# A change to a kernel

A Trainium2 kernel in Tile. Each change is traced through the code before it is run; then its result is given, and at the end why.

## The inputs

From the reference program:

~~~python
D_MODEL = 2048
BATCH = 1
SEQ = 256
DEPTH = 1
DEC_BATCH = 8
DEC_SEQ = 8
PAST_LEN = 2048
PAGE_SIZE = 128
D_SSM = D_MODEL // 2
SSM_GROUP = 16
N_SSM_GROUPS = D_SSM // SSM_GROUP
SSM_STATE = 64
D_CONV = D_MODEL // 2
CONV_WIDTH = 31
D_IN_PROJ = D_SSM + 2 * D_CONV + 2 * D_MODEL
N_EXPERT_GROUPS = 4
EXPERTS_PER_GROUP = 8
N_EXPERTS = N_EXPERT_GROUPS * EXPERTS_PER_GROUP
TOP_K_IN_GROUP = 2
D_EXPERT = D_MODEL // 8
ALPHA = (2 * DEPTH) ** 0.25
BETA = (8 * DEPTH) ** -0.25
LN_EPS = 1e-5
ADA_CHUNKS = 6
kernel_name = "gated_s5_conformer_hmoe_decoder_step"
_first_inputs = setup_inputs
_narrow_inputs = setup_inputs
~~~

The reference program's inputs, by name, type and shape:

~~~text
x_prompt: float32 [1, 256, 2048]
x_sample: float32 [8, 8, 2048]
c_prompt: float32 [1, 2048]
c_sample: float32 [8, 2048]
state_ssm_re: float32 [1, 8, 64, 64]
state_ssm_im: float32 [1, 8, 64, 64]
state_conv: float32 [1, 8, 30, 1024]
w_ada: float32 [1, 2048, 12288]
b_ada: float32 [1, 12288]
w_in: float32 [1, 2048, 7168]
ssm_a_re: float32 [1, 64, 64]
ssm_a_im: float32 [1, 64, 64]
ssm_log_dt: float32 [1, 64]
ssm_b_re: float32 [1, 64, 64, 16]
ssm_b_im: float32 [1, 64, 64, 16]
ssm_c_re: float32 [1, 64, 16, 64]
ssm_c_im: float32 [1, 64, 16, 64]
ssm_d: float32 [1, 1024]
w_s5_val: float32 [1, 1024, 2048]
w_s5_gate: float32 [1, 1024, 2048]
conv_w: float32 [1, 31, 1024]
conv_b: float32 [1, 1024]
conv_ln_g: float32 [1, 1024]
conv_ln_b: float32 [1, 1024]
w_conv_pw: float32 [1, 1024, 2048]
w_out: float32 [1, 2048, 2048]
ln1_g: float32 [1, 2048]
ln1_b: float32 [1, 2048]
moe_w_group: float32 [1, 2048, 4]
moe_b_group: float32 [1, 4]
moe_w_router: float32 [1, 2048, 32]
moe_b_router: float32 [1, 32]
moe_w_up: float32 [1, 32, 2048, 256]
moe_w_gate: float32 [1, 32, 2048, 256]
moe_w_down: float32 [1, 32, 256, 2048]
ln2_g: float32 [1, 2048]
ln2_b: float32 [1, 2048]
~~~

## The kernel

This version passes the check below. Parts that the changes do not touch are left out, as marked.

~~~python
import contextlib
import itertools
import math
import numpy as np
import concourse.bass as bass
import concourse.tile as tile
from concourse import mybir
F32 = mybir.dt.float32
F32R = mybir.dt.float32r
BF = mybir.dt.bfloat16
I32 = mybir.dt.int32
AF = mybir.ActivationFunctionType
OP = mybir.AluOpType
AX = mybir.AxisListType.X
PSUM = bass.MemoryType.PSUM
DRAM = bass.MemoryType.DRAM
D = 2048
KT = D // 128
# ... lines 19 to 21 left out
T = SEQ + NB * TS
# ... lines 23 to 25 left out
G = 64
# ... lines 27 to 31 left out
PW = PS + NB * PB + 2
# ... lines 33 to 58 left out
FINS = ORDER[-2 - 4:-2]
LATE = FINS[-2:]
GROUPS, TILES, RARE = [], [], []
# ... lines 62 to 124 left out
def build(tc, A, O):
    nc = tc.nc
    V, S, GP, PE, SY = nc.vector, nc.scalar, nc.gpsimd, nc.tensor, nc.sync
# ... lines 128 to 142 left out
    def acc():
        return pp.tile([128, 512], F32, name="acc", tag="acc", bufs=4)
# ... lines 145 to 150 left out
    def mm(out, l, r, a, b, skip=True):
        return PE.matmul(out, lhsT=l, rhs=r, start=a, stop=b, skip_group_check=skip)
    tt, ts, stt = V.tensor_tensor, V.tensor_scalar, V.scalar_tensor_tensor
    gt = GP.tensor_tensor
    kc = p0.tile([128, C_N], F32, name="kc")
    S.dma_start(out=kc, in_=A["kc"])
# ... lines 157 to 188 left out
    xt = [pr2.tile([128, D], F32, name=f"xt{i}", tag=("Wa", "Wb", "S")[i]) for i in range(3)]
# ... lines 190 to 196 left out
    S.activation(cN[:, 0:128], cN[:, 0:128], AF.Silu)
    S.activation(cN[:KT, 128:256], cN[:KT, 128:256], AF.Silu)
    ps = tpp()
# ... lines 200 to 205 left out
        S.dma_start(out=bn[:96, :128], in_=A["b_ada"][0].rearrange("(k p) -> k p", p=128))
        ps = tpp()
# ... lines 208 to 234 left out
        ps = pp.tile([128, 512], F32, name="adp", tag="adp", bufs=1)
# ... lines 236 to 257 left out
        tt(tmp, y, y, op=OP.mult)
        tt(tmp, tmp, v, op=OP.mult)
        ts(tmp, tmp, -0.5, 1.5, op0=OP.mult, op1=OP.add)
        tt(y, y, tmp, op=OP.mult)
# ... lines 262 to 264 left out
    def ln0():
        st = stg("st")
        mv = stg("mv")
        for i, (t0, n) in enumerate(TOK):
            for c in range(4):
                V.bn_stats(st[:n, 24 * i + 6 * c:24 * i + 6 * c + 6], xt[i][:n, 512 * c:512 * c + 512])
            V.bn_aggr(mv[:n, 2 * i:2 * i + 2], st[:n, 24 * i:24 * i + 24].rearrange("p (c s) -> p c s", s=6))
            rstd_(mv[:n, 2 * i + 1:2 * i + 2], mv[:n, 16 + i:17 + i], mv[:n, 8 + i:9 + i])
            ts(xt[i][:n], xt[i][:n], mv[:n, 2 * i:2 * i + 1], mv[:n, 8 + i:9 + i], op0=OP.subtract, op1=OP.mult)
            stt(mv[:n, 24 + i:25 + i], mv[:n, 2 * i + 1:2 * i + 2], ALPHA, mv[:n, 8 + i:9 + i],
# ... lines 275 to 282 left out
        ps = tpp()
# ... lines 284 to 300 left out
    def exp_(out, x, a, b, c):
# ... lines 302 to 304 left out
        stt(b, a, -0.693145751953125, x, op0=OP.mult, op1=OP.add)
        stt(b, a, -1.42860682030941723e-6, b, op0=OP.mult, op1=OP.add)
# ... lines 307 to 309 left out
        for f in (720, 120, 24, 6, 2, 1):
            stt(out, out, 1.0 / f, b, op0=OP.add, op1=OP.mult)
        ts(out, out, 1.0, None, op0=OP.add)
        tt(out, out, c.bitcast(F32), op=OP.mult)
    def s5_setup():
# ... lines 315 to 320 left out
        ps = tpp()
# ... lines 322 to 329 left out
        tt(w[4], dt_, are, op=OP.mult)
        exp_(mag, w[4], w[2], w[3], wi)
        tt(phi, dt_, aim, op=OP.mult)
# ... lines 333 to 335 left out
        tt(w[5], phi, ph.bitcast(F32), op=OP.subtract)
# ... lines 337 to 346 left out
        tt(n, a, b, op=OP.add)
# ... lines 348 to 354 left out
        for c in (c1, c2, c3):
            stt(a, n, -c, a, op0=OP.mult, op1=OP.add)
            yield 2200
        tt(a, a, b, op=OP.add)
# ... lines 359 to 362 left out
        stt(n, a, -1.0, a, op0=OP.mult, op1=OP.max)
# ... lines 364 to 373 left out
        tt(den, are, are, op=OP.mult)
        tt(t1, aim, aim, op=OP.mult)
        tt(den, den, t1, op=OP.add)
        V.reciprocal(den, den)
        tt(kre, abr, are, op=OP.mult)
        tt(t1, abi, aim, op=OP.mult)
        tt(kre, kre, t1, op=OP.add)
        tt(kre, kre, den, op=OP.mult)
        tt(kim, abi, are, op=OP.mult)
        tt(t1, abr, aim, op=OP.mult)
        tt(kim, kim, t1, op=OP.subtract)
        tt(kim, kim, den, op=OP.mult)
# ... lines 386 to 392 left out
        tt(bb, bN, kr, op=OP.mult)
        tt(t2, bN, ki, op=OP.mult)
# ... lines 395 to 401 left out
        for h in range(2):
            hs = slice(64 * h, 64 * h + 64)
# ... lines 404 to 406 left out
        for f2 in range(4):
# ... lines 408 to 410 left out
            bh, bl = (pr2.tile([128, 512], F32R, name=n, tag="pd", bufs=2) for n in ("bh", "bl"))
# ... lines 412 to 425 left out
        for r in range(2):
            for f4 in range(2):
# ... lines 428 to 431 left out
                for h in range(2):
                    hs = slice(64 * h, 64 * h + 64)
# ... lines 434 to 440 left out
        ps = tpp()
# ... lines 442 to 451 left out
        ps = tpp()
# ... lines 453 to 467 left out
    def gemm(wv, c0, nk, xh, xl, evac):
# ... lines 469 to 473 left out
        def prod(k0, hi, lo):
            if not pss:
                pss.extend(acc() for _ in range(2))
# ... lines 477 to 486 left out
    class Side:
        def __init__(self, *g):
            self.g, self.debt = list(g), 0.0
        def give(self, ns):
            self.debt += ns
            while self.g and self.debt > 0:
                c = next(self.g[0], None)
                if c is None:
# ... lines 495 to 502 left out
    first = [acc() for _ in range(4)] + [s5p() for _ in range(2)]
# ... lines 504 to 514 left out
        ps = tpp()
# ... lines 516 to 525 left out
    for q in range(4):
        for i, _ in enumerate(ada_set([D + 512 * q, 512 * q])):
# ... lines 528 to 545 left out
    def ev_us(j, ps):
# ... lines 547 to 549 left out
        S.dma_start(out=us_d[j], in_=uf)
        S.copy(uh, ps)
        tt(ul, ps, uh.bitcast(F32), op=OP.subtract)
        for x, part in enumerate((uh, ul)):
            sp_ = GP.dma_start(out=u_d[x, j], in_=part)
        if j == 7:
            with tc.issue_after(sp_.ins):
                for h in range(2):
                    GP.dma_start(out=xT_d[8 * h:8 * h + 8].rearrange("k p t -> p k t"), in_=xnT[h])
                GP.dma_start(out=O["conv_s"][0, :, 0:CW - 1 - TS], in_=A["state_conv"][0, :, TS:CW - 1])
# ... lines 560 to 563 left out
    def ev_ua(j, ps):
# ... lines 565 to 567 left out
        pd = pds[c] = pr2.tile([128, PW], F32, name="pd", tag="pd", bufs=2)
        GP.dma_start(out=pd[:4 * (CW - 1), 32:288].rearrange("p (i c) -> p i c", i=2), in_=sc[:, :, 128 * c:128 * c + 128])
    def ev_ub(j, ps):
# ... lines 571 to 573 left out
        a, pd = uca.pop(c), pds.pop(c)
        tt(a[:, :T], a[:, :T], s[:, :T], op=OP.mult)
        def tail():
            ps_ = pd[:, PS:PS + NB * PB].rearrange("p (b t) -> p b t", b=NB)
            tp = tpp()
            for i in range(2):
                PE.transpose(tp[:, 120 * i:120 * i + 120], pd[:120, 32 + 128 * i:160 + 128 * i], ident[:120, :120])
            S.copy(ps_[:, :, 0:CW - 1], tp[:, :240].rearrange("p (b t) -> p b t", b=NB))
            S.copy(ps_[:, :, CW - 1:], a[:, SEQ:T].rearrange("p (b t) -> p b t", b=NB))
            S.copy(pd[:, CW - 1:PS], a[:, :SEQ])
            GP.memset(pd[:, 0:CW - 1], 0.0)
            GP.memset(pd[:, PW - 2:], 0.0)
            GP.dma_start(out=up_d[c], in_=pd)
# ... lines 587 to 592 left out
    def ev_g(j, ps):
        s = stg("gt")
        S.activation(s[:, :T], ps, AF.Sigmoid)
        S.dma_start(out=gt_d[j - 24], in_=s[:, :T])
    y_hl = {}
    spare = {}
    def s5():
# ... lines 600 to 602 left out
        def load(ft):
            Bs = pr2.tile([128, 4, 2, 128], F32R, name="Bs", tag="Bq", bufs=1)
            us = pa.tile([128, 4, T], F32R, name="us", tag="us")
            for q in range(4):
                rows = slice(32 * q, 32 * q + 32)
# ... lines 608 to 613 left out
        spare["T"] = pr2.tile([128, 1920], F32, name="s5T", tag="T")
        spare["S"] = pr2.tile([128, 2048], F32, name="s5S", tag="S")
# ... lines 616 to 618 left out
        for b in range(4):
# ... lines 620 to 634 left out
            for f in range(2):
# ... lines 636 to 644 left out
                qs = slice(q0 + 4 * f, q0 + 4 * f + 4)
# ... lines 646 to 687 left out
            for f in range(2):
                ft = 2 * b + f
                qs = slice(q0 + 4 * f, q0 + 4 * f + 4)
# ... lines 691 to 712 left out
                stt(yg[:, :T], ur, vT[:, ft:ft + 1], py[:, :T], op0=OP.mult, op1=OP.add)
# ... lines 714 to 717 left out
        for r, (np_, ns_) in enumerate((("re_p", "re_s"), ("im_p", "im_s"))):
# ... lines 719 to 722 left out
            GP.dma_start(out=O[np_][0, 0].rearrange("(q h) p -> q (h p)", h=2), in_=e[:32, :128])
            for i in range(2):
# ... lines 725 to 728 left out
                GP.dma_start(out=O[ns_][0, 4 * i:4 * i + 4].rearrange("b (q h) p -> (b q) (h p)", h=2),
# ... lines 730 to 734 left out
    def conv():
        for c in range(8):
            gt(wide, bc(cwS[:, c, :, :, None], [128, 4, 8, 32]), bc(oneh[:, None, None, :], [128, 4, 8, 32]), op=OP.mult)
            for t0, n, o0, m in ((0, CW - 3 + SEQ, 0, SEQ), (PS, NB * PB - 2, SEQ, NB * TS)):
# ... lines 739 to 744 left out
                for r in range(8):
                    rows = slice(0, 128 if r < 7 else 96)
# ... lines 747 to 754 left out
                S.activation(vf[:, c, o0:o0 + m], ps[:, :m], AF.Identity, bias=vT[:, 8 + c:9 + c])
                yield 2000
    def conv_norm():
        yield 3000
        GP.dma_start(out=O["conv_p"][0, 0], in_=e_d[0:30])
        GP.dma_start(out=O["conv_s"][0, :, CW - 1 - TS:CW - 1], in_=e_d[30:94].rearrange("(b t) c -> b t c", b=NB))
        ps = s5p()
# ... lines 762 to 764 left out
        mu = stg("cmu")[:, :T]
        ts(mu, ps[:, :T], 1.0 / DS, None, op0=OP.mult)
        ps = s5p()
        for c in range(8):
            tt(vf[:, c, :], vf[:, c, :], mu, op=OP.subtract)
# ... lines 770 to 775 left out
        rs = wide.rearrange("p j r x -> p (j r x)")[:, :T]
        ts(va, ps[:, :T], 1.0 / DS, None, op0=OP.mult)
        rstd_(va, tm, rs)
        yield 4500
        for c in range(8):
            v = vf[:, c, :]
            tt(v, v, rs, op=OP.mult)
            S.activation(v, v, AF.Silu, bias=vT[:, 24 + c:25 + c], scale=vT[:, 16 + c:17 + c])
# ... lines 784 to 819 left out
    def ada_g2():
        psg = pp.tile([128, 512], F32, name="adp", tag="adp", bufs=1)
        for k in range(KT + 1):
            raws = []
            for i in range(2):
                raw, c = raw_tile(), 5 * D + 1024 * i
# ... lines 826 to 830 left out
            r = slice(0, 128 if k < KT else 1)
# ... lines 832 to 837 left out
        for b in range(4):
            x, r, o = g2[b % 2], slice(32 * b, 32 * b + 32), 32 * (b + 1 - 2 * (b % 2))
# ... lines 840 to 846 left out
    ada_rest = Side(steps(chain(*[ada_set([p * D + 1024 * i, p * D + 1024 * i + 512])
# ... lines 848 to 902 left out
    w36 = pr2.tile([128, KT, 36], F32, name="w36", tag="pd", bufs=2)
# ... lines 904 to 908 left out
    sums = p0.tile([128, 8], F32, name="sums")
    lg, lb = vT[:, 32:48], vT[:, 48:64]
    bal = p0.tile([128, KT], F32, name="bal")
    def prep():
# ... lines 913 to 925 left out
        ps = tpp()
        mm(ps[:, 0:1], ones, q[:, 0:1], True, True)
        ts(q[:, 1:2], ps[:, 0:1], 1.0 / D, None, op0=OP.mult)
        ts(bt, lb, q[:, 1:2], None, op0=OP.subtract)
        tt(gb, lg, bt, op=OP.mult)
        tt(b2, bt, bt, op=OP.mult)
# ... lines 932 to 940 left out
        V.tensor_copy(sums[:, 0:4], ps[:, 8:12])
# ... lines 942 to 956 left out
        ps = tpp()
# ... lines 958 to 961 left out
    xr, late = {}, []
# ... lines 963 to 972 left out
    def fin_out(j):
# ... lines 974 to 980 left out
        def sums_():
# ... lines 982 to 996 left out
            else:
                late.append(lows)
        later.append(sums_)
        S.activation(g[:, :SEQ], rj[:, :SEQ], AF.Identity, scale=gp[:, j, 0, 0:1])
# ... lines 1001 to 1012 left out
    def ev_out(j, ps):
        x, g1 = xr.pop(j), ada[:, 32 + j, :]
        sm = (lambda a: a[:, SEQ:T].rearrange("p (b t) -> p b t", b=NB))
        stt(r[:, j, :SEQ], ps[:, :SEQ], g1[:, 0:1], x[:, :SEQ], op0=OP.mult, op1=OP.add)
# ... lines 1017 to 1040 left out
    def cut(*shape, parts=128):
# ... lines 1042 to 1047 left out
        elif len(shape) == 3:
            a = a.rearrange("p (a b c) -> p a b c", a=shape[0], b=shape[1])
        return a
    x1tok = [pr1.tile([128, D], F32, name=f"x1tok{i}", tag=("ta", "tb", "tc")[i]) for i in range(3)]
    def x1(i):
        t0, n = TOK[i]
        for k4 in range(4):
            ps = acc()
            ph = slice(0, 128) if i < 2 else slice(64 * (k4 // 2), 64 * (k4 // 2) + 64)
# ... lines 1057 to 1063 left out
            S.activation(x1tok[i][ph, c0:c0 + 512], ps[ph], AF.Identity, bias=xs[ph, 1, i:i + 1],
                         scale=xs[ph, 0, i:i + 1])
# ... lines 1066 to 1074 left out
    S.activation(sums[:, 4:5], sums[:, 3:4], AF.Sqrt)
# ... lines 1076 to 1081 left out
    pst = acc()
# ... lines 1083 to 1088 left out
    c_g, c_gg, c_gb, c_b2 = (sums[:, i:i + 1] for i in range(4))
    mu, va, t1, t2, a1, a2, ez, i1, i2 = (cut(3) for _ in range(9))
    xs = p0.tile([128, 2, 3], F32, name="xs")
    fill("gg")
    ts(mu, s_r, 1.0 / D, None, op0=OP.mult)
    tt(t1, mu, mu, op=OP.mult)
    stt(va, s_r2, 1.0 / D, t1, op0=OP.mult, op1=OP.subtract)
    rstd_(va, t1, a1)
    ts(xs[:, 0, :], a1, ALPHA, None, op0=OP.mult)
    stt(xs[:, 1, :], xs[:, 0, :], -1.0, mu, op0=OP.mult, op1=OP.mult)
    fill("gxgx")
    tt(i1, va, a1, op=OP.mult)
    stt(ez, mu, c_g, s_g, op0=OP.mult, op1=OP.subtract)
    tt(ez, ez, a1, op=OP.mult)
    ts(ez, ez, -1.0 / D, None, op0=OP.mult)
    ts(t1, mu, c_gg, None, op0=OP.mult)
    stt(t1, s_gg, -2.0, t1, op0=OP.mult, op1=OP.add)
    tt(t1, t1, mu, op=OP.mult)
    tt(t1, t1, s_ggr2, op=OP.add)
    tt(t1, t1, a1, op=OP.mult)
    stt(t2, mu, c_gb, s_gb, op0=OP.mult, op1=OP.subtract)
    stt(t1, t2, -2.0, t1, op0=OP.mult, op1=OP.add)
    tt(t1, t1, a1, op=OP.mult)
    ts(t1, t1, c_b2, 1.0 / D, op0=OP.add, op1=OP.mult)
    tt(t2, ez, ez, op=OP.mult)
    tt(va, t1, t2, op=OP.subtract)
# ... lines 1115 to 1118 left out
    tt(pcol, a1, a2, op=OP.mult)
    i2d = tt(i2, va, a2, op=OP.mult)
    ts(val[:, :, 0], mu, -1.0, None, op0=OP.mult)
    V.tensor_copy(val[:, :, 1], i1)
    stt(val[:, :, 2], ez, -1.0, i1, op0=OP.mult, op1=OP.mult)
# ... lines 1124 to 1131 left out
    late[0]()
    psv, psl = acc(), psm[2]
# ... lines 1134 to 1149 left out
    def top1(x, n):
# ... lines 1151 to 1153 left out
        tt(oh, x, bc(mx, [128, 3, n]), op=OP.is_lt)
        stt(oh, oh, 1000.0, pl, op0=OP.mult, op1=OP.add)
        V.tensor_reduce(ix, oh, axis=AX, op=OP.min)
        tt(oh, pl, bc(ix, [128, 3, n]), op=OP.is_equal)
# ... lines 1158 to 1161 left out
    tt(ge, gl, bc(gm, [128, 3, 4]), op=OP.subtract)
# ... lines 1163 to 1167 left out
    stt(es, o1, -BIG, es, op0=OP.mult, op1=OP.add)
    m2, o2 = top1(es, 8)
    e2, dn = cut(3, 1), cut(3, 1)
    tt(e2, m2, m1, op=OP.subtract)
# ... lines 1172 to 1178 left out
    bft = pr2.tile([128, 352], BF, name="bft", tag="pd", bufs=2)
    trib, oneb, ohb = bft[:, 0:128], bft[:, 128:256], bft[:, 256:352].rearrange("p (i e) -> p i e", i=3)
    ohd = tt(ohb, oh[0], oh[1], op=OP.add)
    with tc.issue_after(ohd.ins):
        V.tensor_reduce(gsum, ge, axis=AX, op=OP.add)
        stt(dn, e2, 1.0, gsum, op0=OP.add, op1=OP.mult)
# ... lines 1185 to 1199 left out
    stt(keyr, pc[:, 96:128], 32.0, kr[:, R_31E:R_31E + 32], op0=OP.mult, op1=OP.add)
    stt(c4[:, 1:2], pc[:32, 128:129], 32.0, ei[:32], op0=OP.mult, op1=OP.subtract)
# ... lines 1202 to 1232 left out
        tt(tm2, tmp, oh[c], op=OP.mult)
# ... lines 1234 to 1242 left out
    rso = [pr2.tile([108, T], F32R, name="rso", tag="pd", bufs=2) for h in range(2)]
    def sorted_rows(h):
        ps = acc()
# ... lines 1246 to 1250 left out
    for h, p in enumerate((pos, po2)):
        for i in range(3):
            e, o = h1[:, 1 + 3 * h + i, :], oht[:, i, T * h:T * h + T]
            with tc.issue_after(ohd.ins):
                ts(e, iot, p[0][:, i], None, op0=OP.is_equal)
                ohx = stt(o, iot, p[1][:, i], e, op0=OP.is_equal, op1=OP.add)
# ... lines 1257 to 1267 left out
    XS = pm.tile([128, KT, 2 * T + 32], F32, name="XS")
# ... lines 1269 to 1274 left out
    def after(ins):
        return tc.issue_after(ins.ins) if ins is not None else contextlib.nullcontext()
    def loads():
        for rk in ORDER[:-2]:
# ... lines 1279 to 1316 left out
        tt(grp, slot, lane, op=OP.subtract)
# ... lines 1318 to 1332 left out
    for c in range(4):
        tv = [x.rearrange("p (f kk) -> p kk f", kk=4) for x in parts_of[c][:5]]
        for h in range(2):
            for kk in range(4):
                ps = acc()
# ... lines 1338 to 1341 left out
            g = 2 * c + h
            if g == 0:
                lanes()
            if g > 1:
                table(g - 2)
            if 0 < g < 7:
                places(g - 1)
    by_hand2.__exit__(None, None, None)
    V.tensor_copy(wl, pq[:, NT:3 * NT])
    V.tensor_copy(tid, pq[:, :NT])
    by_hand.__exit__(None, None, None)
    close(cmr2)
    cm2, pm2 = pool(name="pm2", bufs=1, side="right", reuse_waits="tile")
    free += [pm2.tile([128, 2048], F32, name=f"ring{NL + i}") for i in range(NR)]
    S1, S2, SEL = ke[:, E_S1:E_S1 + 32], ke[:, E_S2:E_S2 + 64], ke[:, E_SEL:E_SEL + 64]
    A1 = [pm2.tile([128, 128], F32, name=f"A1_{i}") for i in range(2)]
    for a in A1:
        GP.memset(a, 0.0)
    iota1 = p0.tile([128, T], F32, name="iota1", tag="sdb")
    GP.iota(iota1, pattern=[[1, T]], base=1, channel_multiplier=0, allow_small_or_imprecise_dtypes=True)
    hots = [pm2.tile([128, SEQ + 192], F32R, name=f"hot{i}") for i in range(2)]
    for x in hots:
        for c in (SEQ, SEQ + 128):
            GP.tensor_scalar(x[:, c:c + 64], iota1[:, :64], 0.0, None, op0=OP.mult)
    cla, clb = p0.tile([128, 256], F32R, name="cls", tag="sp"), p0.tile([128, 161], F32, name="clu", tag="cwT")
    hots = [(hots[0], cla[:, :128]), (hots[1], cla[:, 128:])]
    oc, u = clb[:, 33:].rearrange("p (j c) -> p j c", j=4), clb[:, :33]
    th = p0.tile([128, 33], F32, name="th", tag="bT")
    GP.iota(th, pattern=[[TS, 33]], base=SEQ + 1 - TS, channel_multiplier=0, allow_small_or_imprecise_dtypes=True)
    GP.memset(th[:, 0:1], 0.0)
    plo = p0.tile([128, 2, 256], F32R, name="plo", tag="h0")
    tidg = p0.tile([128, len(PACKS)], F32, name="tidg")
    wu = p0.tile([128, NT], F32, name="wu")
    tt(wu, wl[:, :NT], wl[:, NT:], op=OP.mult)
    todo = []
    def tick(n=1):
        for _ in range(min(n, len(todo))):
            todo.pop(0)[1]()
    def drain(kind):
        while any(k == kind for k, _ in todo):
            tick()
    def operands(t, xg):
        _, ng, g0, _ = TILES[t]
        for g in range(ng):
            eng = (V, S)[g % 2]
            with after(state.get(g % 2)):
                off = eng.value_load(tab[0:1, g0 + g:g0 + g + 1], min_val=0, max_val=2 * T)
            state[g % 2] = (V.tensor_copy if g % 2 == 0 else S.copy)(xg[:, :, 32 * g:32 * g + 32],
                                                                     XS[:, :, bass.ds(off, 32)])
        return xg
    def beside(n):
        return x1tok[2][:, 1024:1024 + n]
    def up(t, ps, xg, k, w):
        ng = TILES[t][1]
        ksn = 4 // ng
        for g in range(ng):
            q = (k % ksn) * ng + g
            mm(ps[32 * q:32 * q + 32, :], xg[:, k, 32 * g:32 * g + 32], w, k < ksn, k >= KT - ksn)
    HS, HB = 20, 300
    def soon(rk):
        return tc.high_priority(offset=HB) if HB and ORDER.index(rk) >= HS else contextlib.nullcontext()
    def stage_a(tl, n):
        x = []
        for t in tl:
            rk, ng, _, _ = TILES[t]
            if rk in LATE:
                xg = late[t]["xg"]
            elif ng == 2:
                xg = operands(t, beside(64 * KT).rearrange("p (k l) -> p k l", k=KT))
            else:
                if ng == 4:
                    drain("b")
                xg = operands(t, pm2.tile([128, KT, 32 * ng], F32, name="xg", tag=f"xg{ng}", bufs=2 if ng == 1 else 1))
            x.append((t, s5p("up") if ng == 2 else tpp("up"), xg))
        if tl and rk == FINS[-3]:
            before_late()
        for k in range(KT):
            for t, ps, xg in x:
                with soon(rk):
                    up(t, ps, xg, k, wts[rk][k // 4][1][:, k % 4])
# ... lines 1422 to 1428 stand in the diff
        hot, cl = hots[0]
        for c, m, c1 in ((0, SEQ, 0), (SEQ, 64, SEQ + 64)):
            GP.tensor_scalar(hot[:n, c1:c1 + m], iota1[:n, c:c + m], tids[:n], None, op0=OP.is_equal)
        return hot, classes(tids, n, cl)
    def classes(tids, n, cl):
        GP.tensor_scalar(u[:n], th[:n], tids[:n], None, op0=OP.is_le)
        gt(oc[:n], u[:n, None, :32].to_broadcast([n, 4, 32]), u[:n, None, 1:].to_broadcast([n, 4, 32]), op=OP.subtract)
        ps = acc()
        mm(ps[:, :n], oc[:n].rearrange("p j c -> p (j c)"), ident[:n, :n], True, True)
        S.copy(cl[:, :n], ps[:, :n])
        return cl
    def rows_of(b):
        return slice(64 * (b // 2), 64 * (b // 2) + 64)
    def gates(cl, gz):
        gp = acc()
        for b in range(4):
            j = rows_of(b)
            mm(gp[32 * b:32 * b + 32, :], cl[j, :32].bitcast(F32), g2[b % 2][j, :].bitcast(F32), True, True)
        S.copy(gz, gp)
    hi5, lo5, z5 = *(x.rearrange("p a n -> p (a n)") for x in (phi, plo)), beside(512)
    def gate(b, zs, cl):
        z, r = zs[b]
        j, ps = rows_of(b), acc()
        x, y = cl[j, :r.stop - r.start], g2[b % 2][j, :]
        mm(ps[r, :], *((x.bitcast(F32), y.bitcast(F32)) if r.start else (x, y)), True, True)
        tt(z[r, :], z[r, :], ps[r, :], op=OP.mult)
    def halves(b, zs):
        z, r = zs[b]
        S.copy(hi5[r, :], z[r, :])
        tt(lo5[r, :], z[r, :], hi5[r, :].bitcast(F32), op=OP.subtract)
    def parts(o, r, rows, start=True, stop=True):
        mm(o, rows[r], hi5[r, :], start, False)
        mm(o, rows[r], lo5[r, :], False, stop)
    def prompt(b, zs, hot, i):
        o = acc()
        parts(o, zs[b][1], hot[:, 128 * i:128 * i + 128])
        x = x1tok[i][:, 512 * b:512 * b + 512]
        tt(x, x, o, op=OP.add)
    def sample(b, zs, hot, so):
        h = b // 2
        one = zs[b][1] != zs[(b + 2) % 4][1]
        if one or not h:
            so[0] = acc()
        parts(so[0], zs[b][1], hot[:, SEQ + 64 - 64 * h:SEQ + 192 - 64 * h], one or h == 0, one or h == 1)
        if one or h:
            x = x1tok[2][:, 512 * (b % 2):512 * (b % 2) + 512]
            tt(x, x, so[0], op=OP.add)
    def spread(zs, hot, cl):
        so, bs = [None], [0, 2, 1, 3]
        def add(b, b1):
            for i in range(2):
                prompt(b, zs, hot, i)
            sample(b, zs, hot, so)
            if b1:
                halves(b1, zs)
        def begin():
            gate(0, zs, cl)
            halves(0, zs)
        f = [begin]
        for b, b1 in zip(bs, bs[1:] + [None]):
            if b1:
                f += [lambda b1=b1: gate(b1, zs, cl)]
            f += [lambda b=b, b1=b1: add(b, b1)]
        return f
    pk, AFF, GRD, NL2 = {}, 4, 18, 21
    FT = 5
    FL = 8
    ZB = 6
    SA, SB = 4, 1
    fins, fx, late, lt = {}, [], {}, {}
    mv2 = pm2.tile([128, 3, 16], F32, name="mv2")
    def before_fin(t):
        hot, cl = masks(tid[:, t:t + 1], 128)
        gz = beside(1024)[:, 512:]
        gates(cl, gz)
        if not fx:
            fx.append(pm2.tile([128, D], F32, name="fx", tag="xg4", bufs=1))
            fx.append(pm2.tile([128, 2, 128], F32R, name="hx", tag="a4", bufs=1))
        hx = fx[1]
        GP.tensor_scalar(hx.rearrange("p a s -> p (a s)"), iota1[:, :256], 0.0, None, op0=OP.mult)
        for c in range(4):
            r, h = slice(32 * c, 32 * c + 32), c // 2
            GP.tensor_copy(hx[r, c % 2, 64 * h:64 * h + 64], hot[r, SEQ + 64:SEQ + 128].bitcast(F32))
        fins[t] = hot, hx, gz
    def put(o, lhs, r=slice(0, 128), start=True):
# ... lines 1514 to 1516 left out
    def tok(i, c):
        return x1tok[i][:, 512 * c:512 * c + 512]
    def adds(t, i, c):
        hot, hx, _ = fins[t]
        r = slice(32 * c, 32 * c + 32)
        lhs, r = (hot[r, 128 * i:128 * i + 128], r) if i < 2 else (hx[:, c, :], slice(0, 128))
        o = put(acc(), lhs, r)
        if TILES[t][0] == FINS[-3]:
            stt(tok(i, c), o, 1.0, tok(i, c), op0=OP.mult, op1=OP.add, accum_out=mv2[:, i, c:c + 1])
        else:
            tt(tok(i, c), tok(i, c), o, op=OP.add)
    def scale(t, pd):
        tt(z5, pd, fins[t][2], op=OP.mult)
        S.copy(hi5, z5)
        tt(lo5, z5, hi5, op=OP.subtract)
    def tile_of(rk):
        return next(t for t, x in enumerate(TILES) if x[0] == rk)
    def fin_steps(t, pd):
        if TILES[t][0] == FINS[-3]:
            scale_ = lambda: scale(t, pd)
            return [scale_] + last_norm(t)
        nxt = tile_of(FINS[FINS.index(TILES[t][0]) + 1])
        add = [lambda i=i, c=c: adds(t, i, c) for i in (2, 0, 1) for c in range(2 if i == 2 else 4)]
        return [lambda: scale(t, pd), *add[:2], lambda: before_fin(nxt), *add[2:]]
    def stage_b(t, ps, rare=None):
        rk, ng, g0, _ = TILES[t]
        sg = pm2.tile([128, FE], F32, name="sg", tag="sg", bufs=1)
        aT = pm2.tile([128, 2, 32 * ng], F32, name="aT", tag="aT", bufs=2)
        m_, nq = 32 * ng, 4 // ng
        last, s0, kind, end = True, 0, "b", rk == LATE[-1] and not rare
        if rk in FINS and not rare:
            if rk not in LATE:
                tick(99)
        elif rare:
            hot, cl = masks(tid[:, t:t + 1], 128)
            zs = [(beside(1024)[:, 512 * (c % ng):512 * (c % ng) + 512], slice(m_ * (c // ng), m_ * (c // ng) + m_))
                  for c in range(4)]
        elif ng == 4:
            hot, cl = masks(tid[:, t:t + 1], 128)
            z = pm2.tile([128, D], F32, name="zb", tag="xg4", bufs=1)
            zs = [(z[:, 512 * c:512 * c + 512], slice(0, 128)) for c in range(4)]
        else:
            pi, s0, last = PACK[t]
            kind = "z"
            GP.tensor_copy(tidg[s0:s0 + m_, pi:pi + 1], tid[s0:s0 + m_, t:t + 1])
            if last:
                hot, cl = masks(tidg[:, pi:pi + 1], s0 + m_)
        pq = pp.tile([128, 512], F32, name="pq", tag="adp", bufs=1)
        pt = pq[:, 256:]
        w_ = wl[:, t:t + 1]
        if ng < 4:
            part = pm2.tile([128, 2 * FE], F32, name="part", tag="part", bufs=1)
            with soon(rk):
                S.mul(part, ps, wl[:, NT + t:NT + t + 1])
        tick(SB)
        if ng == 4:
            a = pm2.tile([128, FE], F32, name="a4", tag="a4", bufs=1)
            S.activation(sg, ps[:, FE:], AF.Silu, scale=wl[:, NT + t:NT + t + 1])
            stt(a, ps[:, :FE], wu[:, t:t + 1], sg, op0=OP.mult, op1=OP.mult)
            for j in range(2):
                mm(pt[:, 128 * j:128 * j + 128], a[:, 128 * j:128 * j + 128], ident, True, True)
            V.tensor_copy(aT, pt.rearrange("p (j l) -> p j l", j=2))
        elif ng == 2:
            a = pm2.tile([128, FE], F32, name="a2", tag="a4", bufs=1)
            pv = part.rearrange("p (u j f) -> p u j f", u=2, j=2)
            for j in range(2):
                mm(pq[64 * j:64 * j + 64, :FE], S2, pv[:, :, j, :], True, True)
            S.activation(sg[:, :128], pq[:, 128:256], AF.Silu)
            stt(a[:, :128], pq[:, :128], w_, sg[:, :128], op0=OP.mult, op1=OP.mult)
            mm(pt[:, :128], a[:, :128], ident, True, True)
            V.tensor_copy(aT, pt[:, :128].rearrange("p (j l) -> p j l", j=2))
        else:
            a = A1[t % 2]
            pv = part.rearrange("p (u j f) -> p u j f", u=2, j=4)
            with soon(rk):
                for j in range(4):
                    mm(pq[32 * j:32 * j + 32, :128], S1, pv[:, :, 2 * (j % 2) + j // 2, :], True, True)
                if end:
                    ln_a = late_norm(list(late)[0])
                S.activation(sg[:, :64], pq[:, 64:128], AF.Silu)
                if end:
                    S.activation(sums[:, 4:5], sg[:, 0:1], AF.Sqrt, scale=0.0, bias=1.0)
            tick(0 if end else SB)
            with soon(rk):
                for h in range(2):
                    hs = slice(64 * h, 64 * h + 64)
                    stt(a[hs, hs], pq[hs, :64], w_[hs], sg[hs, :64], op0=OP.mult, op1=OP.mult)
                mm(pt[:, :64], a, SEL, True, True)
                V.tensor_copy(aT, pt[:, :64].rearrange("p (j l) -> p j l", j=2))
        tick(0 if end else SB)
        def down(pd, nb, j, wd):
            if ng == 4:
                for g in range(4):
                    mm(pd[32 * g:32 * g + 32], aT[:, j, 32 * g:32 * g + 32], wd[:, 512 * nb:512 * nb + 512],
                       j == 0, j == 1)
            else:
                for q in range(nq):
                    c = 512 * (q * ng + nb)
                    mm(pd[m_ * q:m_ * q + m_], aT[:, j, :], wd[:, c:c + 512], j == 0, j == 1)
        if rare:
            pds = [s5p("pd") for nb in range(ng)]
            for j in range(2):
                wd = rare(4 + j)
                for nb, pd in enumerate(pds):
                    down(pd, nb, j, wd)
# ... lines 1622 to 1641 stand in the diff
            todo.extend(("f", fn) for fn in fin_steps(t, pd))
            return
        else:
            if kind == "z":
                if s0 == 0:
                    pk["z"] = {}
                    for c in (0, 2, 1, 3):
                        while len([1 for k, _ in todo if k == "z"]) > (4 if c in (0, 2) and ZB == 6 else 0):
                            tick()
                        pk["z"][c] = pm2.tile([128, 512], F32, name="z", tag="z", bufs=ZB)
                zs = [(pk["z"][c], slice(0, s0 + m_)) for c in range(4)]
            for nb in range(ng):
                pd = s5p("pd")
                with soon(rk):
                    for j in range(2):
                        down(pd, nb, j, wts[rk][4 + j][0])
                for q in range(nq):
                    S.copy(zs[q * ng + nb][0][s0:s0 + m_], pd[m_ * q:m_ * q + m_])
        if last:
            todo.extend((kind, fn) for fn in spread(zs, hot, cl))
    xs_ = XS.rearrange("p k t -> p (k t)")
    l2 = []
    ls, tl_ = xs_[:, :D], xs_[:, D:D + 512]
    ys = O["y_s"].rearrange("b s d -> (b s) d")
    def before_late():
        GP.tensor_copy(fx[0][:, 768:896].rearrange("p (c l) -> p c l", c=4),
                       bc(ke[:, None, E_S1:E_S1 + 32], [128, 4, 32]))
        for n, rk in enumerate(LATE):
            t = tile_of(rk)
            xg = pm2.tile([128, KT, 32], F32, name="xg", tag="z", bufs=ZB)
            o = D + 512 + 1024 * n
            f = fx[0][:, 256 + 256 * n:512 + 256 * n]
            late[t] = dict(xg=operands(t, xg), x=xs_[:, o:o + 512], gz=xs_[:, o + 512:o + 1024],
                           one=f[:, :128].rearrange("p (i l) -> p i l", i=4), row=f[:, 128:160], eq=f[:, 160:192],
                           st=f[:, 192:208], idx=f[:, 208:210].bitcast(I32), f=f[:, 210:214])
        def row(t):
            L = late[t]
            ps = acc()
            mm(ps[:, :32], bc(tid[:, t:t + 1], [128, 128]), ident[:, :32], True, True)
            S.copy(L["row"], ps[:, :32])
            for i in range(4):
                GP.tensor_scalar(L["one"][:, i], L["row"], ke[:, E_TK + i:E_TK + i + 1], None, op0=OP.is_equal)
        def places_(t):
            L, td = late[t], tid[:, t:t + 1]
            f = L["f"]
            ts(f[:, 0:1], td, 0.0, ke[:, E_RW + 1:E_RW + 2], op0=OP.is_equal, op1=OP.mult)
            if t == a:
                ts(L["eq"], late[b]["row"], td, None, op0=OP.is_equal)
                V.tensor_reduce(f[:, 1:2], L["eq"], axis=AX, op=OP.max)
                stt(f[:, 0:1], f[:, 1:2], 65536.0, f[:, 0:1], op0=OP.mult, op1=OP.add)
            stt(f[:, 0:1], td, 4.0, f[:, 0:1], op0=OP.mult, op1=OP.add)
            tt(f[:, 0:1], f[:, 0:1], ke[:, E_RW:E_RW + 1], op=OP.add)
            V.tensor_copy(L["idx"][:, 0:1], f[:, 0:1])
            ts(f[:, 1:2], f[:, 0:1], 4.0 * SEQ, 32768.0, op0=OP.is_lt, op1=OP.mult)
            stt(f[:, 1:2], f[:, 0:1], -4.0 * SEQ, f[:, 1:2], op0=OP.add, op1=OP.add)
            V.tensor_copy(L["idx"][:, 1:2], f[:, 1:2])
        def late_gates(t):
            hots.reverse()
            gates(classes(tid[:, t:t + 1], 128, hots[0][1]), late[t]["gz"])
        a, b = late
        steps = [lambda f=f, t=t: f(t) for t in (b, a) for f in (row, late_gates, places_)]
        def quarters(i):
            ps = acc()
            for k in range(4):
                for c in range(4):
                    j = 16 * i + 4 * c + k
                    mm(ps[32 * c:32 * c + 32, 128 * k:128 * k + 128], bc(cols[:, j:j + 1], [128, 32]), ident, True, True)
            S.copy(quarter(i), ps)
        def shares(i):
            for h in range(2):
                r = slice(64 * h, 64 * h + 64)
                S.copy(ls[r, 1024 * i:1024 * i + 1024], l2[i][r, 1024 * h:1024 * h + 1024])
        steps += [lambda i=i, f=f: f(i) for f in (shares, quarters) for i in range(2)]
        todo.extend(("l", fn) for fn in steps)
    cols = ke[:, E_N:E_N + 32]
    def quarter(i):
        return fx[0][:, 928 + 512 * i:1440 + 512 * i]
    def norm2():
        rows = ke[:32, E_N + 32:E_N + 160]
        for i, nm in enumerate(("ln2_g", "ln2_b")):
            GP.dma_start(out=rows[16 * i:16 * i + 16], in_=A[nm].rearrange("o (k p) -> (o k) p", p=128))
        def columns():
            ps = acc()
            PE.transpose(ps[:, :32], rows, ident[:32, :32])
            S.copy(cols, ps[:, :32])
        def wide(i, c):
            ps = acc()
            for k in range(4):
                j = 16 * i + 4 * c + k
                mm(ps[:, 128 * k:128 * k + 128], bc(cols[:, j:j + 1], [128, 128]), ident, True, True)
            S.copy(l2[i][:, 512 * c:512 * c + 512], ps)
        todo.append(("l", columns))
        todo.extend(("l", lambda i=i, c=c: wide(i, c)) for i in range(2) for c in range(4))
    def gather(t):
        ps = acc()
        for i in range(4):
            for c in range(4) if i < 2 else (2 * i - 4, 2 * i - 3):
                v = slice(512 * (c if i < 2 else c % 2), 512 * (c if i < 2 else c % 2) + 512)
                mm(ps[32 * c:32 * c + 32, :], late[t]["one"][:, i], x1tok[min(i, 2)][:, v], i == 0, i == c // 2 + 2)
        S.copy(late[t]["x"], ps)
    def small(st):
        return [st[..., j:j + 1] for j in range(8, 13)]
    def total(i, x, out):
        if i == 2:
            ps = acc()
            for h in range(2):
# ... lines 1748 to 1755 stand in the diff
            for h in range(2):
                SY.dma_start(out=ys[:, 1024 * h + 512 * c:1024 * h + 512 * c + 512], in_=y[64 * h:64 * h + 64])
    def root(st):
        _, va, tmp, _, _ = small(st)
# ... lines 1760 to 1774 stand in the diff
            n = 4 if i < 2 else 2
            mu, va, tmp, rs, nb = small(mv2[:, i, :])
            y, v = tok(i, c), slice(512 * c, 512 * c + 512)
            g, b = (l2[0][:, v], l2[1][:, v]) if i < 2 else (ls[:, v], ls[:, 1024 + 512 * c:1536 + 512 * c])
            if op == "A":
                adds(t, i, c)
            elif op == "M":
                total(i, mv2[:, i, 0:n], mu)
                ts(mu, mu, -1.0 / D, None, op0=OP.mult)
            elif op == "Q":
                S.activation(tl_, y, AF.Square, bias=mu, accum_out=mv2[:, i, 4 + c:5 + c])
            elif op == "V":
                total(i, mv2[:, i, 4:4 + n], va)
# ... lines 1788 to 1820 stand in the diff
        mu, va, tmp, rs, nb = small(st)
        tl = L["gz"] if t == list(late)[1] else tl_
        ps = acc()
        def mean():
            mm(ps[:, 0:1], same, st[:, 0:1], True, True)
            ts(mu, ps[:, 0:1], -1.0 / D, None, op0=OP.mult)
            S.activation(pm2.tile([128, 512], F32, name="sq", tag="z", bufs=ZB), x, AF.Square, bias=mu, accum_out=st[:, 1:2])
            stt(tl, x, mu, quarter(0), op0=OP.add, op1=OP.mult)
        def variance():
            mm(ps[:, 1:2], same, st[:, 1:2], True, True)
            ts(va, ps[:, 1:2], 1.0 / D, EPS, op0=OP.mult, op1=OP.add)
            root(st)
        def last():
# ... lines 1834 to 1842 stand in the diff
            if i in put_:
                tc.declare_no_dep(ins, put_[i], reason="rows of other tokens")
            put_[i] = ins
    put_ = {}
    def affine(cs):
        for c in cs:
            pg, pb = acc(), acc()
            for k in range(4):
                for ps, col in ((pg, vT[:, 32 + 4 * c + k:33 + 4 * c + k]), (pb, bal[:, 4 * c + k:4 * c + k + 1])):
                    mm(ps[:, 128 * k:128 * k + 128], bc(col, [128, 128]), ident, True, True)
            for i in range(3):
                ph = slice(0, 128) if i < 2 else slice(64 * (c // 2), 64 * (c // 2) + 64)
                c0 = 512 * (c if i < 2 else c % 2)
                x = x1tok[i][ph, c0:c0 + 512]
                tt(x, x, pg[ph], op=OP.mult)
                tt(x, x, pb[ph], op=OP.add)
    def release(rk, lo, hi):
        free.extend(w for w, _ in wts[rk][lo:hi])
        prefetch()
    held = []
    DF = 4
    prefetch()
    def when(i, thr, engines):
        _, cnt = nc.values_load_multi_w_load_instructions(
            tab[0:1, i:i + 1], engines=[e.engine for e in engines], min_val=0, max_val=T)
        state.clear()
        return tc.If(cnt[0] > thr)
    def rare():
        eng = (PE, V, S, GP, SY)
        with when(192, 0, eng):
            for t in RARE:
                rk = TILES[t][0]
                with when(160 + rk, TILES[t][3], eng):
                    e = SY.value_load(tab[0:1, 128 + rk:129 + rk], min_val=0, max_val=NE - 1)
                    def chunk(c):
                        return fetch(e, c, pm2.tile([128, D], F32, name="wx", tag="xg4", bufs=1))
                    ng = TILES[t][1]
                    xg = operands(t, beside(32 * ng * KT).rearrange("p (k l) -> p k l", k=KT))
                    ps = tpp("up")
                    for c in range(4):
                        w = chunk(c)
                        for k in range(4 * c, 4 * c + 4):
                            up(t, ps, xg, k, w[:, k % 4])
                    stage_b(t, ps, chunk)
                    tick(99)
                state.clear()
        state.clear()
    for n, rk in enumerate(ORDER[:-2]):
        tl = [t for t, x in enumerate(TILES) if x[0] == rk and t not in RARE]
        if n == GRD:
            tick(99)
            rare()
        if n == AFF:
            affine(range(4))
        if rk == FINS[0]:
            before_fin(tl[0])
# ... lines 1899 to 1905 stand in the diff
            l2.extend(w for w, _ in wts[rk][:2])
            norm2()
        if n < NE - 3:
            release(rk, len(l2) if n == NL2 else 0, 4)
            if TILES[tl[0]][1] < DF:
                while held:
                    release(held.pop(0), 4, 6)
                release(rk, 4, 6)
            else:
# ... lines 1915 to 1924 stand in the diff
    while opened:
        close(opened[-1])
_OUTS = [("y_p", (1, SEQ, D)), ("y_s", (NB, TS, D)), ("re_p", (1, 1, G, P)), ("im_p", (1, 1, G, P)),
         ("conv_p", (1, 1, CW - 1, DS)), ("re_s", (1, NB, G, P)), ("im_s", (1, NB, G, P)),
         ("conv_s", (1, NB, CW - 1, DS))]
_INS = ["x_prompt", "x_sample", "c_prompt", "c_sample", "state_ssm_re", "state_ssm_im", "state_conv",
        "w_ada", "b_ada", "w_in", "ssm_a_re", "ssm_a_im", "ssm_log_dt", "ssm_b_re", "ssm_b_im", "ssm_c_re",
        "ssm_c_im", "ssm_d", "w_s5_val", "w_s5_gate", "conv_w", "conv_b", "conv_ln_g", "conv_ln_b", "w_conv_pw",
        "w_out", "ln1_g", "ln1_b", "moe_w_group", "moe_b_group", "moe_w_router", "moe_b_router", "moe_w_up",
        "moe_w_gate", "moe_w_down", "ln2_g", "ln2_b"]
def kernel(**inputs):
    import concourse.bacc as bacc
    from concourse.bass_utils import run_bass_kernel_spmd
    nc = bacc.Bacc("TRN2", target_bir_lowering=False, num_devices=1)
    arrays = {f"in_{n}": np.ascontiguousarray(inputs[n]) for n in _INS}
    arrays.update(zip(("in_kc", "in_kr", "in_ke"), constants()))
    A = {n[3:]: nc.dram_tensor(n, a.shape, mybir.dt.from_np(a.dtype), kind="ExternalInput").ap()
         for n, a in arrays.items()}
    O = {n: nc.dram_tensor(f"out_{n}", s, F32, kind="ExternalOutput").ap() for n, s in _OUTS}
    with tile.TileContext(nc, schedule_with_timeline_sim=True) as tc:
        build(tc, A, O)
    r = run_bass_kernel_spmd(nc, [arrays], core_ids=[0])
    return tuple(r.results[0][f"out_{n}"] for n, _ in _OUTS)
~~~

## The check

Each version is built for the chip and then run in the instruction-level simulator with its race detector on. The run must end, and the outputs must be finite and agree with the reference within bounds. A version can fail by a data race, a semaphore race, a deadlock, NaN or inf, wrong values, a read of memory that it has not written, or a refusal by the build. The simulator fills memory that was never written with NaN and refuses most reads of bytes that still belong to an earlier tile. Tile gives a tile its slot at its first write; tiles of one tag take their slots in the order in which the code first writes them, while other ready work may be reordered; a deadlock over slots is found when the kernel is built.

## Change 1, to the kernel above

~~~diff
--- before.py
+++ after.py
@@ -1422,7 +1422,7 @@
             if rk not in FINS:
                 tick((k + 1) * n // KT - k * n // KT)
             elif k % 4 == 3:
-                tick(FT if rk not in LATE else FL if rk == LATE[0] else (6, 5, 3, 2)[k // 4])
+                tick(FT if rk not in LATE else FL if rk == LATE[0] else (4, 2, 0, 0)[k // 4])
         return [ps for _, ps, _ in x]
     def masks(tids, n):
         hots.reverse()
@@ -1622,20 +1622,28 @@
             for nb, pd in enumerate(pds):
                 S.copy(beside(1024)[:, 512 * nb:512 * nb + 512], pd)
         elif rk in FINS:
-            if rk == LATE[-1]:
-                ln_a[0]()
-                tick(2)
-                ln_a[1]()
-                tick(2)
             pd = s5p("pd")
             with soon(rk):
                 for j in range(2):
                     down(pd, 0, j, wts[rk][4 + j][0])
                 if rk == LATE[-1]:
+                    pass_on()
+                    ln_a[0]()
+                    tick(1)
+                    ln_a[1]()
+                    tick(2)
+                    late_add(t, pd)
+                    ln_b = late_norm(t)
+                    ln_b[0]()
                     ln_a[2]()
+                    tick(1)
+                    ln_b[1]()
+                    tick(2)
+                    ln_b[2]()
                     tick(99)
                     for x in outs:
                         out(*x)
+                    return
                 if rk in LATE:
                     late_add(t, pd)
                     return
@@ -1748,8 +1756,11 @@
                 mm(ps[64 * h:64 * h + 64, 0:2], S2, x[:, 0:2], True, True)
             x = ps[:, 0:2]
         V.tensor_reduce(out, x, axis=AX, op=OP.add)
+    def own(i, c):
+        o = D + 512 + 2048 + 512 * (4 * i + c)
+        return xs_[:, o:o + 512]
     def out(i, c):
-        y, v = tok(i, c), slice(512 * c, 512 * c + 512)
+        y, v = own(i, c), slice(512 * c, 512 * c + 512)
         if i < 2:
             SY.dma_start(out=O["y_p"][0, 128 * i:128 * i + 128, v], in_=y)
         else:
@@ -1760,15 +1771,11 @@
         S.activation(tmp, va, AF.Sqrt)
     def factor(st):
         mu, va, tmp, rs, nb = small(st)
-        if st is not mv2:
-            nb = None
         V.reciprocal(rs, tmp)
         tt(tmp, rs, rs, op=OP.mult)
         tt(tmp, tmp, va, op=OP.mult)
         ts(tmp, tmp, -0.5, 1.5, op0=OP.mult, op1=OP.add)
         tt(rs, rs, tmp, op=OP.mult)
-        if nb is not None:
-            tt(nb, mu, rs, op=OP.mult)
     outs = []
     def last_norm(t):
         def step(op, i, c):
@@ -1788,33 +1795,31 @@
                 ts(va, va, 1.0 / D, EPS, op0=OP.mult, op1=OP.add)
             elif op == "R":
                 root(mv2)
+            elif op == "F":
                 factor(mv2)
             elif op == "X":
                 for x in late:
                     gather(x)
-            elif op == "N":
-                S.activation(y, y, AF.Identity, bias=nb, scale=rs)
-            elif op in "Gg":
-                (tt if op == "G" else gt)(y, y, g, op=OP.mult)
-            elif op in "Bb":
-                (gt if op == "B" else tt)(y, y, b, op=OP.add)
+            elif op == "T":
+                stt(own(i, c), y, mu, g, op0=OP.add, op1=OP.mult)
+            elif op == "O":
+                stt(own(i, c), own(i, c), rs, b, op0=OP.mult, op1=OP.add)
                 outs.append((i, c))
-        seq = ("A20 A21 A00 A01 M2 A02 A03 Q20 Q21 M0 A10 A11 Q00 Q01 A12 A13 X Q02 Q03 M1 "
-               "Q10 Q11 Q12 Q13 V2 V0 V1 R N20 G20 B20 N21 G21 B21 N00 G00 B00 N01 G01 B01 N10 G10 b10 N11 G11 b11 "
-               "N02 G02 B02 N12 G12 b12 N03 G03 B03 N13 G13 b13")
+        seq = ("A20 A21 A00 A01 M2 A02 A03 Q20 Q21 M0 A10 A11 Q00 Q01 A12 A13 V2 X Q02 T20 Q03 T21 M1 Q10 T00 Q11 T01 "
+               "Q12 T02 Q13 T03 V0 V1 R T10 T11 T12 F O20 O21 T13 O00 O10 O01 O11 O02 O12 O03 O13")
         return [lambda x=x: step(x[0], int((x + "0")[1]), int((x + "00")[2])) for x in seq.split()]
     def late_add(t, pd):
         L = late[t]
         z, x, st = L["gz"], L["x"], L["st"]
         tt(z, pd, z, op=OP.mult)
         stt(x, z, 1.0, x, op0=OP.mult, op1=OP.add, accum_out=st[:, 0:1])
+    def pass_on():
         a, b = late
-        if t == a:
-            ps = acc()
-            for c in range(4):
-                r = slice(32 * c, 32 * c + 32)
-                mm(ps[r, :], L["eq"][r], z[r], True, True)
-            tt(late[b]["x"], late[b]["x"], ps, op=OP.add)
+        ps = acc()
+        for c in range(4):
+            r = slice(32 * c, 32 * c + 32)
+            mm(ps[r, :], late[a]["eq"][r], late[a]["gz"][r], True, True)
+        tt(late[b]["x"], late[b]["x"], ps, op=OP.add)
     def late_norm(t):
         L, same = late[t], fx[0][:, 768:896]
         x, st = L["x"], L["st"]
@@ -1834,9 +1839,8 @@
             factor(st)
             stt(x, tl, rs, quarter(1), op0=OP.mult, op1=OP.add)
         return [mean, variance, last]
-    def late_out(t):
-        for o, i in ((O["y_s"].rearrange("b t (c n) -> (b t c) n", c=4), 1),
-                     (O["y_p"].rearrange("o t (c n) -> (o t c) n", c=4), 0)):
+    def late_out(o, i):
+        for t in late:
             ins = GP.indirect_dma_start(
                 out=o, out_offset=bass.IndirectOffsetOnAxis(ap=late[t]["idx"][:, i:i + 1], axis=0),
                 in_=late[t]["x"], in_offset=None, bounds_check=o.shape[0] - 1, oob_is_err=False).ins
@@ -1899,7 +1903,7 @@
         if n == NE - 3:
             by_hand3 = tc.manual_schedule(engines={e.engine for e in (PE, S, V, GP)})
             by_hand3.__enter__()
-            S.activation(sums[:, 4:5], mv2[:, 0, 11:12], AF.Silu, scale=0.0, bias=0.0)
+            S.activation(sums[:, 4:5], mv2[:, 0, 10:11], AF.Silu, scale=0.0, bias=0.0)
         for t, ps in zip(tl, stage_a(tl, 16 if rk == FINS[0] else 0 if rk in FINS else SA if len(tl) == 1 else 0)):
             stage_b(t, ps)
         if n == NL2:
@@ -1915,10 +1919,8 @@
                 held.append(rk)
                 if len(held) > 1:
                     release(held.pop(0), 4, 6)
-    for f in late_norm(tl[0]):
-        f()
-    for t in late:
-        late_out(t)
+    late_out(O["y_s"].rearrange("b t (c n) -> (b t c) n", c=4), 1)
+    late_out(O["y_p"].rearrange("o t (c n) -> (o t c) n", c=4), 0)
     by_hand3.__exit__(None, None, None)
     for c in (cmm, cm2, cmr1):
         close(c)
~~~

### Trace

1. Hunks in diff order.
- H1: `stage_a` ticks for `LATE[-1]` go from (6,5,3,2) to (4,2,0,0); touches `todo` only.
- H2: for `LATE[-1]`, `down` comes first, then `pass_on`, `ln_a`, `late_add`, `ln_b`, `tick(99)`, `out`; PSUM tags `acc` (4 slots), `s5p`; SBUF tag `z` (6).
- H3: `own(i, c)`, 512 columns of `xs_` from 4608 + 512(4i+c); `out` reads it.
- H4: `factor` stops writing `nb`.
- H5: ops N, G, B become F, T, O; new `seq`; `pass_on` leaves `late_add`.
- H6: `late_out` loops outputs outside, `late` inside.
- H7: a ScalarE dummy reads `mv2` column 10, not 11.
- H8: tail drops `late_norm`, calls `late_out` twice.

2. Bounds of `own`. T = 256 + 64 = 320, so `XS` holds 16 × 672 = 10752 columns. `ls` is 0..2048, `tl_` 2048..2560, `late` n=0 2560..3584, n=1 3584..4608. `own(0,0)` starts at 4608, `own(1,3)` ends at 8704, `own(2,0)` is 8704..9216 and `own(2,1)` ends at 9728. Inside, disjoint, no new tile.

3. Is `XS` still needed when T writes it? Its reader is `operands`, with `bass.ds(off, 32)`. `before_late()` runs in `stage_a` of `FINS[-3]` and copies both late `xg` out; later `stage_a` calls take `late[t]["xg"]`. T steps enter `todo` in `stage_b` of `FINS[-3]`, afterwards. The dynamic reads span every k of `XS`, so Tile's access history puts the T writes behind them, as write after read.

4. Queue count. The old `seq` has 28 + 30 = 58 steps, plus `scale_` 59. Old ticks: `LATE[0]` 4×8 + 3 = 35; `LATE[-1]` 16 + 1 = 17; then `ln_a`. The new `seq` has 49 steps, plus `scale_` 50. Whether "l" steps are gone: `norm2` (n = 21) gives 9, `before_late` 10; `FINS[-3]` ticks 4×5 in `stage_a` and `stage_b` starts with `tick(99)` since `rk not in LATE`. So the queue is empty when the 50 enter.
- Positions, `scale_` = 1: A20..A13 2–17, V2 18, X 19, Q02 20, T20 21, M1 24, Q13 31, T03 32, V0 33, V1 34, R 35, T10 36, T11 37, T12 38, F 39, O20 40, O21 41, T13 42, O00 43, O10 44, O01 45, O11 46, O02 47, O12 48, O03 49, O13 50.
- `LATE[0]`: `stage_a` runs 1–32, `stage_b` 33–35, then `late_add(a)`; X (19) has written `L["x"]` by then.
- `LATE[-1]`: `stage_a` runs 36–41, the first `tick(SB)` 42; H2 ticks run 43, 44–45, 46, 47–48, and `tick(99)` 49–50. All ten O steps fill `outs` before the `out` loop.

5. Value order inside `seq`. T needs `mu`: M2 before T20, M0 before T00, M1 (24) before T10 (36). V2 follows Q20, Q21; V0 follows Q03; V1 follows Q13. O follows F and its own T (T13 at 42, O13 at 50). `mu` is −mean, so T gives (y − mean)·g and O gives that·rs + b, the same as N, G, B. X now reads `x1tok` that nothing normalises in place, after A13. `g` for i = 2 is `ls`, written by `shares` before the queue emptied. Operands are SBUF with `[128,1]` scalars on VectorE, all starting at partition 0.

6. R and F split. `root(mv2)` writes column 10 for all three i from column 9; F reads 10 and 9, writes 11 and overwrites 10. Between 35 and 39 only T steps run, reading column 8. `nb` (column 12) has no reader left: N is gone and `late_norm` only unpacks it.

7. H7: is `mv2[:, 0, 10:11]` written? FINS = `ORDER[-6:-2]`, and `LATE[-1]` is the last of `ORDER[:-2]`; with NE = 32 entries that is n = 29 = NE − 3 (ORDER's length is left out; the ticks fit this). At that point step 35, R, has just been traced, so column 10 is written. Column 11 would not be, F being 39, which explains the move. Under the old count 35 ≥ 29 covered R with `factor`. F's later VectorE write of column 10 against this ScalarE read is a tracked write after read.

8. `pass_on` moved. It reads `late[a]["eq"]` (`places_`) and `late[a]["gz"]` (z from `late_add(a)`), adds into `late[b]["x"]` (X). Does anything overwrite a's `gz`? In `late_norm(a)`, `tl` is `tl_`, since t is not `list(late)[1]`. `late_add(b)` comes after `pass_on`, so b's sum `st[:, 0:1]` includes a's share. The last Q writer of `tl_` is 31, before `ln_a[0]`.

9. `acc` slots, 4. `late_norm(a)` calls `acc()` first but writes it in `mean`, after `pass_on` has written its own; a slot is given at first write. `pass_on`'s tile is freed by its `tt`. Tile A lives from `ln_a[0]` to `ln_a[1]`, tile B from `ln_b[0]` to `ln_b[1]`. The O steps ticked between take no PSUM. At most two or three are live, and no release waits on a later first write.

10. Written bits in `ps`. `variance` starts with `start=True`, clearing bits over the bank but not data; column 0 was already read by `ts(mu, ...)`, and column 1 is overwritten. The Trainium skill's page "PSUM — Partial Sum Buffer" states that such a matmul clears bits, not data.

11. Tag `z`, 6 slots: two late `xg` (readers are the `up` matmuls, traced earlier) and two `sq`. The second `sq` is first written in `ln_b[0]`; its predecessors' readers are all earlier in each engine's order. `pd` from `s5p` is held until `late_add(t, pd)`; nothing between takes `s5p`.

12. b's chain. `late_add` writes z = `gz`, x, `st[0]`; `mean` writes `tl` = b's `gz` after x has consumed z; `variance` and `root` write columns 9, 10; `last` writes x. a and b have separate `st`. `ln_a[2]` reads `tl_`, written in `ln_a[0]`, untouched by b. In manual order each engine's waits point to earlier-traced producers, so no cycle forms; `soon` priorities act within traced dependencies.

13. Outputs. `out` DMAs write all rows from `own`; the indirect scatters then overwrite late rows. The `out` DMAs and the scatters are on different queues, which do not order them; the order comes from Tile's tracking of `y_s` and `y_p`, with `out` traced first. `declare_no_dep` pairs only a's and b's scatters to one output i: trips are (y_s a), (y_s b, no-dep on a), (y_p a), (y_p b, no-dep on a), the same pairs as before. Duplicated tokens of a are pushed out of bounds by the 65536 term, so the rows are distinct. The `if i in put_` body is indented inside the `for t` loop, with i now a parameter.

14. Weighing. No step found a certain fault. The riskiest new access is the ScalarE read of `mv2[:, 0, 10:11]`, closed by R at queue position 35 being reached exactly by `LATE[0]`'s 32 + 3 ticks; next is the T write into `XS`, closed by `before_late()` preceding it. The remaining doubt is an off-by-one in that count from unseen lines, or a slot deadlock under the manual schedule. The forecast is a pass.

Verdict before the run: it passes the check (chance of passing: 80 in 100).

### Result

The version passed the check. It also gave the right result on a Trainium2 chip.

## Why change 1 passed

A near version read memory that it had not written, or went out of bounds:

~~~text
RuntimeError: Attempt to read data for sbuf tensor mv2_10788 (id: 1163) accessed memory that's potentially conflicting with
  - y_hi_1772 (line 617, 
~~~

From that version to this one:

~~~diff
--- before.py
+++ after.py
@@ -1904,5 +1904,5 @@
             by_hand3 = tc.manual_schedule(engines={e.engine for e in (PE, S, V, GP)})
             by_hand3.__enter__()
-            S.activation(sums[:, 4:5], mv2[:, 0, 11:12], AF.Silu, scale=0.0, bias=0.0)
+            S.activation(sums[:, 4:5], mv2[:, 0, 10:11], AF.Silu, scale=0.0, bias=0.0)
         for t, ps in zip(tl, stage_a(tl, 16 if rk == FINS[0] else 0 if rk in FINS else SA if len(tl) == 1 else 0)):
             stage_b(t, ps)
~~~

The tightest spot is the ScalarE dummy traced at `n == NE - 3`, `S.activation(sums[:, 4:5], mv2[:, 0, 10:11], AF.Silu, scale=0.0, bias=0.0)`. The change splits R from F. With `scale_` as step 1, R is step 35 and F is step 39. `LATE[0]` ticks 4×8 in `stage_a` and 3×`SB` in `stage_b`, 35 in all. So `root(mv2)` has just written column 10 (`tmp`), while column 11 (`rs`) gets its first write from `V.reciprocal(rs, tmp)` in F, four steps later.

The near version kept `mv2[:, 0, 11:12]`. Its message names a read of `mv2` on memory conflicting with `y_hi`, an earlier tile. It does not name the instruction, but the versions differ in this line alone, so that read is the cause. The rule comes from the check and the message: most reads of bytes still belonging to an earlier tile are refused, this one included. `scale=0.0` did not exempt it.

The old kernel read column 11 safely because R, step 29 there, called `factor(mv2)` too. The near version on a chip: not run.

The trace in hindsight. The forecast was right. Step 7 decided it, on step 4's count: R at 35, F at 39, ticks 32 + 3, all confirmed. Steps that rested on left-out lines or a guess: step 7 (length of `ORDER`, n = 29), step 4 (empty queue, where `n == NL2` falls against `FINS`), steps 3 and 13 (Tile ordering the `bass.ds` reads of `XS` and the scatters behind `out`), step 12 (order under `manual_schedule`). The pass and the near failure together place the dummy between R and F, which settles the off-by-one doubt; the build found no slot deadlock.

To carry over. When a queued step is split or reordered, recount the ticks up to every read of its outputs traced outside the queue, a dummy activation with `scale=0.0` included, and check that the columns it reads are written by then.
